# A change to a kernel

A Trainium2 kernel in raw Bass. Each change is traced through the code before it is run; then its result is given, and at the end why.

## The inputs

From the reference program:

~~~python
D_MODEL = 1024
BATCH = 1
SEQ = 256
DEPTH = 4
N_MIXERS = 3
EPS = 1e-6
SB_HEAD_DIM = 64
SB_HEADS = D_MODEL // SB_HEAD_DIM
Q_BLOCK = 128
CHUNK = 128
SG_WIDTH = D_MODEL
SG_GROUPS = 8
SG_HEAD_DIM = SG_WIDTH // SG_GROUPS
SSM_GROUP = 16
SSM_GROUPS = D_MODEL // SSM_GROUP
SSM_STATE = 64
DT_MIN = 1e-3
DT_MAX = 1e-1
D_FF = 2816
CONV_K = 3
N_A = (DEPTH + 2) // 3
N_B = (DEPTH + 1) // 3
N_C = DEPTH // 3
DEPTH_2 = 1
HEAD_DIM = 64
ROPE_DIM = HEAD_DIM // 4
ROPE_THETA = 500000.0
NORM_EPS = 1e-6
ATTN_SCALE = HEAD_DIM ** -0.5
NSA_HEADS = 8
NSA_GROUPS = 2
NSA_REP = NSA_HEADS // NSA_GROUPS
CMP_LEN = 32
CMP_STRIDE = 16
CMP_HIDDEN = 256
SEL_BLOCK = 64
SEL_TOPN = 8
WINDOW = 512
WIN_QBLOCK = 128
NSA_QCHUNK = 64
MOBA_HEADS = 8
MOBA_BLOCK = 256
MOBA_TOPK = 3
MOBA_QCHUNK = 16
PAD_MULT = 256
D_FF_2 = ((-(-8 * D_MODEL // 3)) + 255) // 256 * 256
PLE_DIM = 256
IN_COLS = sum(IN_SPLITS)
IN_CUTS = tuple(int(c) for c in np.cumsum(IN_SPLITS)[:-1])
def setup_inputs(seed=0):
    out = dict(first_inputs(seed))
    for name, value in second_inputs(seed + 1).items():
        if name != "x":
            out[name + "_2"] = value
    return out
def setup_inputs(seed=0):
    import zlib
    import numpy as np
    out = dict(_drawn_inputs(seed))
    spreads = {}
    factors = {'sg_norm_g': 2.926,
     'ssm_lam_re': 8.0,
     'ssm_log_dt': 2.749,
     'ssm_b_re': 3.601,
     'ssm_b_im': 3.583,
     'ssm_c_re': 3.63,
     'ssm_c_im': 3.501,
     'ffn_conv_b': 4.392,
     'nsa_q_gain_2': 6.33,
     'nsa_kc_gain_2': 8.0,
     'nsa_ks_gain_2': 8.0,
     'nsa_kw_gain_2': 8.0,
     'nsa_pe_k_2': 8.0,
     'nsa_pe_v_2': 3.957,
     'moba_q_gain_2': 6.347,
     'moba_k_gain_2': 7.138,
     'g_ple_2': 3.645}
    for name, (base, spread) in spreads.items():
        noise = np.random.default_rng([zlib.crc32(name.encode()), seed]).standard_normal(out[name].shape)
        drawn = base * np.exp(spread * noise) if base else spread * noise
        out[name] = __import__('jax').numpy.asarray(drawn.astype(out[name].dtype))
    for name, factor in factors.items():
        out[name] = (out[name] * factor).astype(out[name].dtype)
    return out
~~~

## The kernel

This version passes the check below. Parts that the changes do not touch are left out, as marked.

~~~python
from contextlib import ExitStack
import numpy as np
import concourse.bass as bass
from concourse import mybir
ALU = mybir.AluOpType
ACT_F = mybir.ActivationFunctionType
AX = mybir.AxisListType
F32 = mybir.dt.float32
F32R = mybir.dt.float32r
I32 = mybir.dt.int32
P = 128
T = 256
# ... lines 13 to 56 left out
class Signals:
    def __init__(self):
        self.handle, self.count, self.value, self.final = {}, {}, {}, False
    def up(self, name, *key, by=1):
        of = SEMAPHORE.get(name, name)
        n = self.count.get(of, 0) + by
        self.count[of] = n
        assert self.value.get((name, key), n if self.final else None) == (n if self.final else None), (name, key)
        self.value[name, key] = n
        return self.handle.get(of), by
    def on(self, name, *key):
        return SEMAPHORE.get(name, name), self.value[name, key] if self.final else 0
    def settle(self, handles):
        self.handle, self.count, self.final = handles, {}, True
class Nop:
    def then_inc(self, sem, by):
        return self
# ... lines 74 to 77 left out
    def wait_ge(self, name, value):
        if self.e is not None and self.seen.get(name, 0) < value:
            self.seen[name] = value
            self.e.wait_ge(self.sig.handle[name], value)
# ... lines 82 to 89 left out
    def tensor_tensor(self, *a, **k):
        return NOP if self.e is None else self.e.tensor_tensor(*a, **k)
    def tensor_scalar(self, *a, **k):
        return NOP if self.e is None else self.e.tensor_scalar(*a, **k)
    def scalar_tensor_tensor(self, *a, **k):
        return NOP if self.e is None else self.e.scalar_tensor_tensor(*a, **k)
# ... lines 96 to 111 left out
    def dma_start(self, *a, **k):
        return NOP if self.e is None else self.e.dma_start(*a, **k)
def carve(ar, off, *dims):
    n = int(np.prod(dims))
    v = ar[:, off:off + n]
    if len(dims) == 2:
        v = v.rearrange("p (a b) -> p a b", b=dims[1])
    elif len(dims) == 3:
        v = v.rearrange("p (a b c) -> p a b c", b=dims[1], c=dims[2])
    elif len(dims) == 4:
        v = v.rearrange("p (a b c d) -> p a b c d", b=dims[1], c=dims[2], d=dims[3])
    return v
# ... lines 124 to 141 left out
        up, dn = (A["ffn_w_up"][l], A["ffn_w_down"][l]) if l < 4 else (A["w_ffn_in_2"][0], A["w_ffn_out_2"][0])
# ... lines 143 to 145 left out
                    tile(("up", l, s, blk), rows(up, 0, 8, s * DFF + blk * 256, s * DFF + (blk + 1) * 256), 8, 256)
# ... lines 147 to 186 left out
class Net:
    def __init__(self, nc, A, out, stack):
        self.nc, self.A, self.out = nc, A, out
        self.sig = Signals()
        self.up, self.on = self.sig.up, self.sig.on
# ... lines 192 to 201 left out
        self.ar = sb("arena", [P, 10240])
        self.ar2 = sb("arena2", [P, 9216])
# ... lines 204 to 214 left out
        self.s5w = nc.dram_tensor("s5w", [8, P, 1024], F32, kind="Internal").ap()
# ... lines 216 to 218 left out
        self.jk = carve(self.ar, 8192, 2, D)
        self.cst = carve(self.ar2, 8192, 7, P)
        self.wsS = carve(self.ar2, 7168, 8, P)
        self.wsT = carve(self.ar2, 6144, 8, P)
# ... lines 223 to 230 left out
    def loads(self, sp):
        for i, (key, src, k, n) in enumerate(self.plan):
# ... lines 233 to 235 left out
            if i == 0:
                sp.dma_start(dst[:, 0:4, :], src[:, 0:4, :]).then_inc(*self.up("raw_first", by=16))
                sp.dma_start(dst[:, 4:8, :], src[:, 4:8, :]).then_inc(*self.up("raw0", 0, by=16))
            else:
                sp.dma_start(dst, src).then_inc(*self.up(f"raw{i % NRAW}", i, by=16))
            if key == ("gv", 1, 1):
                self.bias_rows(sp)
    def cut_hi(self, ac, key, ahead=NHL - 1):
# ... lines 244 to 259 left out
    def cut_lo(self, dv, key, ahead=NHL - 1):
# ... lines 261 to 368 left out
        po.affine_select(out=self.ident[:, :], in_=self.ident[:, :], compare_op=ALU.not_equal, fill=1.0, base=0,
                         pattern=[[-1, P]], channel_multiplier=1).then_inc(*self.up("const", "ident"))
        po.memset(self.nones[:, :], -1.0).then_inc(*self.up("const", "nones"))
        po.wait_ge(*self.on("const", "nones"))
        po.affine_select(out=self.ntri[:, :], in_=self.nones[:, :], compare_op=ALU.is_ge, fill=0.0, base=0,
                         pattern=[[-1, P]], channel_multiplier=1).then_inc(*self.up("const", "ntri"))
        po.memset(self.hpi[:, :], float(np.pi / 2)).then_inc(*self.up("const", "hpi"))
        po.memset(self.mhalf[:, :], -0.5).then_inc(*self.up("const", "mhalf"))
    def setup_sp(self, sp):
        xin = self.A["x"].rearrange("b (t p) d -> p (b t) d", p=P)
        for j in range(2):
            for t in range(2):
                c = slice(j * 512, (j + 1) * 512)
                sp.dma_start(self.x[:, t, c], xin[:, t, c]).then_inc(*self.up(f"x_in{t}{j}", by=16))
        pst = self.ar[:, 0:P]
        sp.dma_start(pst[0:64, :], self.A["norm_g"].rearrange("a b (k p) -> (a b k) p", p=P)).then_inc(*self.up("gains_in", by=16))
    def gains_pe(self, pe):
        pe.wait_ge(*self.on("gains_in"))
        pe.wait_ge(*self.on("const", "ident"))
        pe.transpose(self.B[0][:, 0:64], self.ar[0:64, 0:P], self.ident[0:64, 0:64]).then_inc(*self.up("gains_turned"))
# ... lines 389 to 403 left out
    def diag(self, st):
        return carve(self.ar, 2048, 2, P) if st == "second" else carve(self.ar, 8192, 2, P)
    def wait_x(self, e, st, t, j, half=False):
        if st == "stick0":
            e.wait_ge(*self.on(f"x_in{t}{j}"))
        elif half:
# ... lines 410 to 412 left out
    def norm_act(self, ac, st, gcol, more=None):
# ... lines 414 to 491 left out
    def conv_buf(self, blk):
        return carve(self.ar, (blk % 2) * 1024, 4, 256)
    def gate_buf(self, blk):
        return carve(self.ar, 2048 + (blk % 2) * 512, 2, 256)
    def prod_buf(self, blk):
        return carve(self.ar, 3072 + (blk % 2) * 512, 2, 256)
# ... lines 498 to 504 left out
                    w = self.tile(pe, "up", l, s, blk)
# ... lines 506 to 522 left out
    def ffn_act(self, ac, l, hook=None):
# ... lines 524 to 558 left out
    def ffn_dve(self, dv, l, nxt, hook=None):
# ... lines 560 to 597 left out
    def stick_bufs(self):
        m, w, ln = ([self.ar[:, o + 384 * i:o + 384 * i + 384] for i in range(n)] for o, n in ((6144, 4), (7680, 4), (9216, 2)))
        return carve(self.ar, 0, 8, 256), carve(self.ar, 2048, 8, 256), carve(self.ar, 4096, 2, D), (m, ln, w)
# ... lines 601 to 606 left out
    def stick_pe(self, pe, st, early=None):
# ... lines 608 to 649 left out
        def values(p):
# ... lines 651 to 657 left out
            elif 1 <= p < 5:
# ... lines 659 to 691 left out
    def stick_act(self, ac, st, early=None):
# ... lines 693 to 702 left out
        def fill(what, *key):
            if what == "proj":
                self.cut_hi(ac, ("proj", st, key[0]))
            elif what == "qk":
# ... lines 707 to 742 left out
    def stick_dve(self, dv, st, nxt, early=None):
# ... lines 744 to 786 left out
    def stick_pool(self, po, st, early=None):
# ... lines 788 to 802 left out
    def conv_rows_pool(self, po):
# ... lines 804 to 806 left out
        po.dma_start(cst[:, 0:4, :], cw[0:512, :].rearrange("(a r) p -> r a p", r=P)).then_inc(*self.up("cv_in0", by=16))
        po.dma_start(cst[0:16, 4, :], cw[512:528, :]).then_inc(*self.up("cv_in1", by=16))
        po.dma_start(cst[16:128, 4, :], cb[0:112, :]).then_inc(*self.up("cv_in2", by=16))
        po.dma_start(cst[0:64, 5, :], cb[112:176, :]).then_inc(*self.up("cv_in3", by=16))
        for i, name in enumerate(("g_mix_2", "g_ffn_2", "g_ple_2", "sg_norm_g", "ssm_d")):
            po.dma_start(cst[8 * i:8 * i + 8, 6, :], A[name].rearrange("a (k p) -> (a k) p", p=P)).then_inc(*self.up(f"g_in{i}", by=16))
        po.dma_start(cst[40:48, 6, :], A["final_norm_g"].rearrange("(k p) -> k p", p=P)).then_inc(*self.up("g_in5", by=16))
    def early_pool(self, po):
        def at(n):
            if n == 1:
                self.conv_rows_pool(po)
                po.dma_start(self.wsS, self.A["sg_w_s"][0].rearrange("g t s -> t g s")).then_inc(*self.up("ws_in", by=16))
# ... lines 819 to 862 left out
    def gating_bufs(self):
        return (carve(self.ar, 0, 8, 256), carve(self.ar, 2048, 2, D), carve(self.ar, 4096, 8, P), carve(self.ar, 5120, 2, D),
                [self.ar[:, 7168 + i * 256:7424 + i * 256] for i in range(3)])
    def bias_rows(self, sp):
# ... lines 867 to 869 left out
        sp.dma_start(bB.rearrange("p a b -> p (a b)"),
                     self.A["sg_b"].rearrange("a g t -> (a g t)").partition_broadcast(P)).then_inc(*self.up("bias_in", by=16))
# ... lines 872 to 974 left out
    def s5_views(self):
        v = [carve(self.ar2, 4608 + 32 * i, 32) for i in range(12)]
# ... lines 977 to 984 left out
        k["row"] = [self.ar2[0:32, 4096 + P * i:4096 + P * i + P] for i in range(4)]
        return k
    def s5_prep_bufs(self):
        a, a2 = self.ar, self.ar2
        return {"br": carve(a2, 5120, 32, 16), "bi": carve(a2, 5632, 32, 16), "Bp": a2[:, 0:4096].rearrange("p (q c i h) -> p q c i h", q=32, c=2, i=4),
                "bm": [carve(a2, 7168 + 512 * i, 32, 16) for i in range(4)], "T": carve(a, 4096, 32, 2, 64),
                "tm": [carve(a2, 2048 * i, 32, 64) for i in range(2)],
                "c": [carve(a, 4096 + 1024 * i, 8, 2, 64) for i in range(2)], "E0": [carve(a, 6144 + 1024 * i, 32, 32) for i in range(2)],
                "e0": [carve(a, 8192 + 512 * i, 32, 16) for i in range(2)], "em": [carve(t, 0, 32, 16) for t in (self.em, self.p2)],
                "TT": a[:, 4096:6144].rearrange("p (j q i n) -> p j q i n", j=4, q=4, i=4), "KP": carve(a2, 8192, 8, 4, 32), "DE": carve(a2, 8192, 8, 32),
                "KT": a[:, 9216:10240].rearrange("p (j d n) -> p j d n", j=8, d=4),
                "BM": [a[:, 6144 + 1024 * i:7168 + 1024 * i] for i in range(2)]}
    def s5_in(self):
        return self.ar2[:, 0:4096].rearrange("p (j q c s) -> p j q c s", j=8, q=4, c=2)
    def s5_out(self):
        return self.ar2[:, 4096:8192].rearrange("p (c q d h) -> p c q d h", c=2, q=32, d=4)
# ... lines 1001 to 1003 left out
    def s5_params_pool(self, po):
        k, b, A = self.s5_views(), self.s5_prep_bufs(), self.A
        row = k["row"]
        po.dma_start(row[0], A["ssm_lam_re"].rearrange("a (q g) p -> (a q) (g p)", g=2)).then_inc(*self.up("lam0", by=16))
        po.dma_start(row[1], A["ssm_lam_im"].rearrange("a (q g) p -> (a q) (g p)", g=2)).then_inc(*self.up("lam1", by=16))
        po.dma_start(row[3][:, 0:2], A["ssm_log_dt"].rearrange("a (q g) -> (a q) g", g=2)).then_inc(*self.up("lam2", by=16))
# ... lines 1010 to 1013 left out
        po.dma_start(b["br"], A["ssm_b_re"][0].rearrange("(q g) p h -> (g p) q h", g=2)).then_inc(*self.up("b_in0", by=16))
        po.dma_start(b["bi"], A["ssm_b_im"][0].rearrange("(q g) p h -> (g p) q h", g=2)).then_inc(*self.up("b_in1", by=16))
# ... lines 1016 to 1059 left out
        sq, p2 = carve(self.ar2, 4992, 2, 32), k["p2"]
# ... lines 1061 to 1079 left out
        po.dma_start(self.s5w.rearrange("j p n -> p j n")[:, :, 0:512],
                     self.ar[:, 4096:8192].rearrange("p (j n) -> p j n", j=8)).then_inc(*self.up("s5w_tab", by=16))
# ... lines 1082 to 1105 left out
    def s5_powers_pool(self, po):
        k, b, A = self.s5_views(), self.s5_prep_bufs(), self.A
        C4, em = self.s5_out(), b["em"]
        for c, name in enumerate(("ssm_c_re", "ssm_c_im")):
            for g in range(2):
                po.dma_start(b["c"][c][:, :, g, :], A[name][0].rearrange("(j a) h p -> (a h) j p", a=8)).then_inc(*self.up(f"c_in{2 * c + g}", by=16))
# ... lines 1112 to 1119 left out
        po.memset(self.ar[:, 4096:6144], 0.0).then_inc(*self.up("s5_zero"))
# ... lines 1121 to 1177 left out
    def s5_prep_act(self, ac, l):
# ... lines 1179 to 1187 left out
        def at1(blk):
            if blk + 1 in self.S5_B:
# ... lines 1190 to 1193 left out
                for hf in range(2):
                    j = 2 * (blk - self.S5_K - 1) + hf
                    ac.wait_ge(*(self.on("s5_turned", 1, blk, hf) if blk in self.S5_B else self.on("s5_turned", 1, self.S5_K, 0)))
                    for g in range(2):
                        ins = ac.activation(b["BM"][hf].rearrange("p (a g h) -> p a g h", a=32, g=2)[:, :, g, :],
                                            self.ar2[:, 512 * j:512 * j + 512].rearrange("p (a h) -> p a h", h=16), ACT_F.Copy, scale=par6[:, g:g + 1])
                    ins.then_inc(*self.up("s5_bm", blk + 1, hf))
            if blk in self.S5_TOEP:
# ... lines 1202 to 1210 left out
                ins.then_inc(*self.up("s5_toep", h, part))
                if part:
                    ac.wait_ge(*self.on("s5_toep", h, 1))
                    for jj in range(4):
                        ac.dma_start(self.s5w[4 * h + jj, :, 512:1024], b["TT"][:, jj, :, :, :].rearrange("p q i n -> p (q i n)")).then_inc(
                            *self.up(f"s5w_t{jj}", h, by=16))
        return at0 if l == 0 else at1
    def s5_prep_dve(self, dv, l):
        k, b = self.s5_views(), self.s5_prep_bufs()
        par, par6, nar6 = self.s5_masks()
        pi, eye = self.small("s5i", 4).bitcast(I32), self.small("s5eye", 32)
        def exponent(which):
            dv.wait_ge(*self.on("s5_exponent", which))
            dv.tensor_copy(k["ti"], k["t1"]).then_inc(*self.up("s5_int", which))
            dv.wait_ge(*self.on("s5_int", which))
            dv.tensor_scalar(k["ti"], k["ti"], 23, None, ALU.logical_shift_left).then_inc(*self.up("s5_scale", which))
        def at0(blk):
            if blk == 1:
                dv.wait_ge(*self.on("s5_turned", 0, 1, 0))
                dv.tensor_copy(self.ar2[:, 4608:4704], self.B[0][:, 0:96]).then_inc(*self.up("prep_out", 0, 1))
            if blk == 2:
                exponent("dt")
            if blk == 3:
                exponent("mag")
            if blk == 5:
                dv.wait_ge(*self.on("s5_den"))
                dv.reciprocal(k["den"], k["den"]).then_inc(*self.up("s5_rden"))
            if blk == 6:
                dv.wait_ge(*self.on("s5_iota"))
                dv.tensor_scalar(pi[:, 1:2], pi[:, 0:1], 4, 1, ALU.arith_shift_right, ALU.bitwise_and)
                dv.tensor_scalar(pi[:, 2:3], pi[:, 0:1], 6, 1, ALU.arith_shift_right, ALU.bitwise_and).then_inc(*self.up("s5_par", 0))
                dv.wait_ge(*self.on("s5_par", 0))
                dv.tensor_copy(par[:, 1:2], pi[:, 1:2])
                dv.tensor_copy(par6[:, 1:2], pi[:, 2:3]).then_inc(*self.up("s5_par", 1))
                dv.wait_ge(*self.on("s5_par", 1))
                dv.tensor_scalar(par[:, 0:1], par[:, 1:2], -1.0, 1.0, ALU.mult, ALU.add)
                dv.tensor_scalar(par6[:, 0:1], par6[:, 1:2], -1.0, 1.0, ALU.mult, ALU.add).then_inc(*self.up("s5_par", 2))
                dv.wait_ge(*self.on("s5_par", 2))
                dv.tensor_scalar(nar6, par6, -1.0, None, ALU.mult)
                dv.tensor_reduce(self.small("s5sel", 64), self.ident[:, :].rearrange("p (g s) -> p s g", g=2), AX.X, ALU.add)
                dv.tensor_reduce(eye, self.ident[:, :].rearrange("p (q n) -> p n q", q=4), AX.X, ALU.add).then_inc(*self.up("s5_par", 3))
        def at1(blk):
            banks = [self.B[2 * ((blk + 1) % 2) + i] for i in range(2)]
            if blk == 0:
                dv.wait_ge(*self.on("s5_par", 3))
            if blk in self.S5_B:
                for hf in range(2):
                    j = 2 * (blk - self.S5_B[0]) + hf
                    dv.wait_ge(*self.on("s5_turned", 1, blk, hf))
                    ins = dv.tensor_copy(self.ar2[:, 512 * j:512 * j + 512], banks[hf][:, :])
                ins.then_inc(*self.up("prep_out", 1, blk))
            if blk in self.S5_C:
                c = blk - 1
                for hf in range(2):
                    dv.wait_ge(*self.on("s5_turned", 1, blk, hf))
                    ins = dv.tensor_tensor(b["E0"][c][:, 16 * hf:16 * hf + 16, :].rearrange("p q (g h) -> p q g h", g=2),
                                           banks[hf][:, :].rearrange("p (q g h) -> p q g h", q=16, g=2),
                                           (nar6 if c else par6).unsqueeze(1).unsqueeze(3).to_broadcast([P, 16, 2, 16]), ALU.mult)
                ins.then_inc(*self.up("prep_out", 1, blk))
            if blk == self.S5_K:
                dv.wait_ge(*self.on("s5_turned", 1, blk, 0))
                bv = banks[0][:, :].rearrange("p (j i h) -> p j i h", j=8, i=4)
                for i in range(4):
                    ins = dv.tensor_tensor(b["KT"][:, :, 3 - i, :].rearrange("p j (g h) -> p j g h", g=2),
                                           bv[:, :, i, :].unsqueeze(2).to_broadcast([P, 8, 2, 16]),
                                           par.unsqueeze(1).unsqueeze(3).to_broadcast([P, 8, 2, 16]), ALU.mult)
                ins.then_inc(*self.up("prep_out", 1, blk))
                dv.wait_ge(*self.on("prep_out", 1, blk))
                dv.wait_ge(*self.on("s5_d"))
                dv.tensor_tensor(b["KT"][:, :, 0, :], b["KT"][:, :, 0, :], b["DE"], ALU.add).then_inc(*self.up("s5_kd"))
            if blk == self.S5_KP:
                dv.wait_ge(*self.on("s5_turned", 1, blk, 0))
                for hf in range(2):
                    ins = dv.tensor_copy(b["KP"][:, 4 * hf:4 * hf + 4, :, :].rearrange("p j q n -> p (j q n)"), banks[hf][:, :])
                ins.then_inc(*self.up("prep_out", 1, blk))
        return at0 if l == 0 else at1
    def s5_bufs(self):
        a = self.ar
        r = {"t": [carve(a, 6144 + 512 * i, 4, 2, 64) for i in range(2)], "z": [carve(a, 7168 + 512 * i, 4, 2, 64) for i in range(2)],
             "cz": [carve(a, 8192 + 512 * i, 4, 2, 64) for i in range(2)], "sz": [carve(a, 9216 + 512 * i, 4, 2, 64) for i in range(2)],
             "um": [a[:, 3072 + 512 * i:3584 + 512 * i].rearrange("p (g q c) -> p g q c", g=2, q=4) for i in range(2)]}
        return carve(a, 0, 8, 4, 64), a[:, 2048:2560].rearrange("p (a b) -> p a b", b=256), r
# ... lines 1293 to 1299 stand in the diff
        return [(t[:, 0:512] if j % 2 else self.ar[:, 5120 + 512 * c:5632 + 512 * c]).rearrange("p (a g h) -> p a g h", g=2, h=16)
                for c, t in enumerate((self.em, self.p2))]
    def glu_bank(self, hf, c, t):
        return self.B[4 - 4 * hf + 2 * t + c]
    def s5_pe(self, pe):
        U4, _, R = self.s5_bufs()
        B = self.B
        def u_slot(s):
            w = self.tile(pe, "su", s)
            if s >= 2:
                pe.wait_ge(*self.on("u_act", s - 2))
                pe.wait_ge(*self.on("u_dve", s - 2))
            if s == 0:
                ins = self.feat_major_pair(pe, w, B[4], "s5")
            else:
                for m in range(2):
                    ins = self.feat_major(pe, w, m, 8, B[4 + s % 2][:, m * 256:(m + 1) * 256], self.xh, self.xl)
            ins.then_inc(*self.up("tile", "su", s))
        def drive(j):
            pe.wait_ge(*self.on("u_masked" if j < 4 else "u_masked_act", j))
            pe.wait_ge(*self.on("prep_out", 1, self.S5_B[-1]))
            if j >= 2:
                pe.wait_ge(*self.on("bu", j - 2))
            for qq in range(4):
                for c in range(2):
                    for g in range(2):
                        o = B[j % 2][64 * g:64 * g + 64, (2 * qq + c) * 64:(2 * qq + c + 1) * 64]
                        ins = pe.matmul(o, self.s5_in()[:, j, qq, c, :], R["um"][j % 2][:, g, qq, :], start=True, stop=True)
            ins.then_inc(*self.up("drive", j))
        def read_out(j):
            toep, xc = self.s5_toep(j), self.s5_xc(j)
            cz, sz = R["cz"][j % 2], R["sz"][j % 2]
            def y(qq, i):
                return B[2 + (j // 2) % 2][32 * qq:32 * qq + 32, (j % 2) * 256:(j % 2) * 256 + 256].rearrange("p (c i) -> p c i", i=4)[:, :, i]
            if j >= 4:
                pe.wait_ge(*self.on("y_gelu", (j - 4) // 2))
            pe.wait_ge(*self.on(f"toep_in{j % 2}", j))
            for i in range(4):
# ... lines 1338 to 1346 stand in the diff
                        for qq in range(4):
                            ins = pe.matmul(y(qq, i)[:, 1:64], xc[c].rearrange("p a g h -> p a (g h)")[:, 4 * qq + i, :], src[:, qq, c, 0:63],
                                            start=False, stop=c == 1 and src is sz, skip_group_check=True)
            ins.then_inc(*self.up("y", j))
        def glu(hf, c, s):
            w = self.tile(pe, "glu", hf, c, s)
            if s == 0:
                if hf == 0:
                    pe.wait_ge(*self.on("u_act", 3))
                    pe.wait_ge(*self.on("u_dve", 3))
                else:
                    pe.wait_ge(*self.on("bu", 7))
            pe.wait_ge(*self.on("ol", "s5", 2 * s + 1))
            for t in range(2):
                if hf and s == 0 and t:
                    pe.wait_ge(*self.on("y_gelu", 3))
                for k in range(4):
                    kk, tt_ = 4 * s + k, slice(t * P, (t + 1) * P)
                    ins = self.mm3(pe, self.glu_bank(hf, c, t)[:, :], self.oh[:, kk, tt_], self.ol[:, kk, tt_], w[0][:, k, :], w[1][:, k, :],
                                   kk == 0, kk == 7)
                ins.then_inc(*(self.up("tile", "glu", hf, c, s) if t else self.up("glu_first", hf, c, s)))
        u_slot(0)
        u_slot(1)
        drive(0)
        drive(1)
        u_slot(2)
        drive(2)
        u_slot(3)
        drive(3)
        for j in range(8):
            read_out(j)
            if j < 4:
                drive(j + 4)
            if j in (4, 6):
                glu(0, (j - 4) // 2, 0)
        glu(1, 0, 0)
        glu(1, 1, 0)
        for hf in range(2):
            glu(hf, 1, 1)
            glu(hf, 0, 1)
    def s5_load_tab(self, ac, j):
        ac.wait_ge(*self.on("s5w_tab"))
        if j >= 3:
            ac.wait_ge(*self.on("drive", j - 1))
        else:
            ac.wait_ge(*self.on("s5_toep", 1, 1))
        ac.dma_start(self.s5_tab(j).rearrange("p q c t -> p (q c t)"), self.s5w[j, :, 0:512]).then_inc(*self.up(f"tab_in{j % 3}", j, by=16))
# ... lines 1394 to 1401 stand in the diff
        ac.wait_ge(*self.on("s5_e", 3, 1))
        if j >= 2:
            ac.wait_ge(*self.on("y", j - 2))
        for c in range(2):
            for g in range(2):
                ins = ac.activation(self.s5_xc(j)[c][:, :, g, :], self.s5_out()[:, c, 4 * j:4 * j + 4, :, :].rearrange("p q d h -> p (q d) h"),
                                    ACT_F.Copy, scale=par6[:, g:g + 1])
        ins.then_inc(*self.up("s5_xc", j))
    def s5_magnitudes(self, ac, j):
        _, par6, _ = self.s5_masks()
        mg, m4 = self.s5_mag(j), self.s5_views()["mag4"]
        ac.wait_ge(*(self.on("scan", j - 2) if j >= 2 else self.on("drive", j)))
        for c in range(2):
            ac.activation(mg[:, :, c, 1:64], m4[:, 4 * j:4 * j + 4].unsqueeze(2).to_broadcast([P, 4, 63]), ACT_F.Copy)
        ac.activation(mg[:, :, :, 0], par6[:, 0:1].unsqueeze(2).to_broadcast([P, 4, 2]), ACT_F.Copy, scale=0.0).then_inc(*self.up("s5_mag", j))
    def s5_masked(self, ac, j):
        U4, _, R = self.s5_bufs()
        par, _, _ = self.s5_masks()
        ac.wait_ge(*self.on("u_act", j // 2))
        ac.wait_ge(*self.on("u_dve", j // 2))
        ac.wait_ge(*self.on("drive", j - 2))
        for g in range(2):
            ins = ac.activation(R["um"][j % 2][:, g, :, :], U4[:, j, :, :], ACT_F.Copy, scale=par[:, g:g + 1])
        ins.then_inc(*self.up("u_masked_act", j))
    def s5_unfold(self, e, s, own):
        U4, _, _ = self.s5_bufs()
        e.wait_ge(*self.on("tile", "su", s))
        for qq in own:
            for i in range(4):
                src = self.B[4 + s % 2][32 * qq:32 * qq + 32, :].rearrange("p (m c i) -> p m c i", m=2, i=4)[:, :, :, i]
                dst = U4[32 * i:32 * i + 32, 2 * s:2 * s + 2, qq, :]
                ins = e.activation(dst, src, ACT_F.Copy) if own[0] == 0 else e.tensor_copy(dst, src)
        ins.then_inc(*self.up("u_act" if own[0] == 0 else "u_dve", s))
    def s5_act(self, ac):
        _, yT, R = self.s5_bufs()
        B = self.B
        def gelu(n):
            ac.wait_ge(*self.on("y", 2 * n + 1))
            if n:
                ac.wait_ge(*self.on("ol", "s5", n - 1))
            ac.activation(yT, B[2 + n % 2][:, :].rearrange("p (a b) -> p a b", b=256), ACT_F.Gelu_apprx_tanh).then_inc(*self.up("y_gelu", n))
            ac.wait_ge(*self.on("y_gelu", n))
            ac.activation(self.oh[:, 2 * n:2 * n + 2, :], yT, ACT_F.Copy).then_inc(*self.up("oh", "s5", n))
        for j in range(3):
            self.s5_load_tab(ac, j)
        for j in range(2):
            self.s5_load_toep(ac, j)
        self.cut_hi(ac, ("su", 0))
        self.s5_unfold(ac, 0, (0, 1))
        self.cut_hi(ac, ("su", 1))
        self.s5_expand(ac, 0)
        self.s5_unfold(ac, 1, (0, 1))
        self.s5_magnitudes(ac, 0)
        self.s5_magnitudes(ac, 1)
        self.cut_hi(ac, ("su", 2))
        self.s5_expand(ac, 1)
        self.s5_unfold(ac, 2, (0, 1, 2))
        self.s5_load_tab(ac, 3)
        self.cut_hi(ac, ("su", 3))
        self.s5_magnitudes(ac, 2)
        self.s5_masked(ac, 4)
        self.s5_unfold(ac, 3, (0, 1, 2))
# ... lines 1464 to 1474 stand in the diff
                self.s5_load_tab(ac, j + 5)
            if j < 4:
                self.s5_magnitudes(ac, j + 4)
            if j < 2:
                self.s5_masked(ac, j + 6)
            if j % 2 and j != 3:
                gelu(j // 2)
            if j == 4:
                self.cut_hi(ac, ("glu", 0, 0, 0))
            if j == 6:
                self.cut_hi(ac, ("glu", 0, 1, 0))
        self.cut_hi(ac, ("glu", 1, 0, 0))
        self.cut_hi(ac, ("glu", 1, 1, 0))
        for hf in range(2):
            self.cut_hi(ac, ("glu", hf, 1, 1))
            self.cut_hi(ac, ("glu", hf, 0, 1))
            for t in range(2):
                g = self.ar[:, 4096 + 512 * (2 * hf + t):4608 + 512 * (2 * hf + t)]
                ac.wait_ge(*(self.on("tile", "glu", hf, 1, 1) if t else self.on("glu_first", hf, 1, 1)))
                ac.activation(g, self.glu_bank(hf, 1, t)[:, :], ACT_F.Sigmoid).then_inc(*self.up("glu_gate", hf, t))
    def s5_pool(self, po):
        U4, _, R = self.s5_bufs()
        par, _, _ = self.s5_masks()
        for j in range(4):
            po.wait_ge(*self.on("u_act", j // 2))
            po.wait_ge(*self.on("u_dve", j // 2))
            if j >= 2:
                po.wait_ge(*self.on("drive", j - 2))
# ... lines 1503 to 1515 stand in the diff
        def turn_in(n):
            tab = self.s5_tab(n)
            t1, t2 = R["t"]
            bu = B[n % 2][:, :].rearrange("p (q c t) -> p q c t", q=4, c=2)
            c, s = (tab[:, :, i:i + 1, :].to_broadcast([P, 4, 2, 64]) for i in range(2))
            dv.wait_ge(*self.on("drive", n))
            dv.wait_ge(*self.on(f"tab_in{n % 3}", n))
            if n:
                dv.wait_ge(*self.on("z_in", n - 1))
            dv.tensor_tensor(t1, bu, c, ALU.mult)
            dv.tensor_tensor(t2, bu, s, ALU.mult).then_inc(*self.up("bu", n))
        def turned(n):
            z, (t1, t2) = R["z"][n % 2], R["t"]
# ... lines 1529 to 1535 stand in the diff
            z = R["z"][n % 2].rearrange("p q c t -> p (q c t)")
            dv.wait_ge(*self.on("z_in", n))
            dv.wait_ge(*self.on("s5_mag", n))
            dv.tensor_tensor_scan(z, self.s5_mag(n).rearrange("p q c t -> p (q c t)"), z, 0.0, ALU.mult, ALU.add).then_inc(*self.up("scan", n))
        def turn_out(n):
            dv.wait_ge(*self.on("scan", n))
# ... lines 1542 to 1548 stand in the diff
            dv.tensor_tensor(self.ol[:, 2 * n:2 * n + 2, :], yT, self.oh[:, 2 * n:2 * n + 2, :].bitcast(F32),
                             ALU.subtract).then_inc(*self.up("ol", "s5", n))
        self.cut_lo(dv, ("su", 0))
        self.s5_unfold(dv, 0, (2, 3))
        self.cut_lo(dv, ("su", 1))
        turn_in(0)
        self.s5_unfold(dv, 1, (2, 3))
        turned(0)
        turn_in(1)
        scan(0)
        turn_out(0)
        turned(1)
        self.s5_unfold(dv, 2, (3,))
        for n in range(2, 9):
            if n < 8:
                turn_in(n)
            scan(n - 1)
            turn_out(n - 1)
            if n < 8:
                turned(n)
            if n == 2:
                self.s5_unfold(dv, 3, (3,))
            if n == 3:
                self.cut_lo(dv, ("glu", 0, 0, 0), 0)
            if n == 5:
                low(0)
            if n == 6:
                low(1)
                self.cut_lo(dv, ("glu", 0, 1, 0), 0)
        self.cut_lo(dv, ("glu", 0, 0, 0))
        low(2)
        self.cut_lo(dv, ("glu", 0, 1, 0))
        low(3)
        self.cut_lo(dv, ("glu", 1, 0, 0))
        self.cut_lo(dv, ("glu", 1, 1, 0))
        for hf in range(2):
            self.cut_lo(dv, ("glu", hf, 1, 1))
            self.cut_lo(dv, ("glu", hf, 0, 1), 2 - hf)
            for t in range(2):
                g = self.ar[:, 4096 + 512 * (2 * hf + t):4608 + 512 * (2 * hf + t)]
                if hf and t:
                    self.sums_dve(dv, nxt, 0)
                dv.wait_ge(*self.on("glu_gate", hf, t))
                dv.wait_ge(*(self.on("tile", "glu", hf, 0, 1) if t else self.on("glu_first", hf, 0, 1)))
                dv.tensor_tensor(g, g, self.glu_bank(hf, 0, t)[:, :], ALU.mult).then_inc(*self.up("glu_prod", hf, t))
                xs = self.x[:, t, hf * 512:(hf + 1) * 512]
                dv.wait_ge(*self.on("glu_prod", hf, t))
                if hf and t:
                    self.diag_dve(dv, nxt, 0)
                    dv.tensor_tensor(xs[:, 0:256], xs[:, 0:256], g[:, 0:256], ALU.add).then_inc(*self.up("x_half", nxt))
                    dv.tensor_tensor(xs[:, 256:512], xs[:, 256:512], g[:, 256:512], ALU.add).then_inc(*self.up("x_new", nxt, 1, 1))
                else:
                    dv.tensor_tensor(xs, xs, g, ALU.add).then_inc(*self.up("x_new", nxt, t, hf))
        self.rstd(dv, nxt, 1)
    def nsa_views(self):
        a2 = self.ar2
        v = {"CM": carve(a2, 5632, 3, P), "CM2": carve(a2, 6016, 2, 16), "GG": carve(a2, 6048, 6, 64), "ROT": carve(a2, 6432, 2, 2, 8),
             "ROTC": carve(a2, 6464, 2, 8), "REP": carve(a2, 6480, 8, 16), "BDM": carve(a2, 6608, 8), "DUP": carve(a2, 6624, 2, P),
             "PE_T": carve(a2, 6880, 2, 16), "W2": carve(a2, 6912, 2, 2, 64), "PST": carve(a2, 7168, 2, P), "BD": carve(a2, 7424, 8, 64),
             "KC": carve(a2, 7936, 2, 64), "VC": carve(a2, 8064, 2, 64), "KCT": carve(a2, 5376, 32), "HID": carve(a2, 8208, 2, 2, 30),
             "SCR": carve(a2, 8336, 256), "PS": carve(a2, 8600, 2, 256), "FG": carve(self.ar, 6144, D), "FG2": carve(self.ar, 7168, D)}
        for name, n in (("iv", 8), ("an", 24), ("sn", 24), ("cs", 24), ("rt", 24), ("pf", 3)):
            v[name] = self.small(name, n)
        v["pi"] = self.small("pi", 3).bitcast(I32)
        return v
    def nsa_prep_pool(self, po):
        v, A = self.nsa_views(), self.A
        inv = np.float32(500000.0) ** (-np.arange(8, dtype=np.float32) / np.float32(8))
        CM, CM2, REP, BDM, GG = v["CM"], v["CM2"], v["REP"], v["BDM"], v["GG"]
        po.wait_ge(*self.on("x_new", "ffn3", 1, 1))
        for i in range(8):
            ins = po.memset(v["iv"][:, i:i + 1], float(inv[i]))
        ins.then_inc(*self.up("nsa_const", "iv"))
        po.memset(CM, 0.0)
        po.memset(CM2, 0.0)
        po.memset(REP[0:16, :, :], 0.0)
        po.memset(v["KC"][0:16, :, :], 0.0)
        po.memset(v["VC"][0:16, :, :], 0.0)
        po.memset(BDM, 1.0).then_inc(*self.up("nsa_const", "set"))
        po.wait_ge(*self.on("nsa_const", "set"))
        diag = CM[:, 0:3:2, :]
        po.affine_select(out=diag, in_=diag, compare_op=ALU.is_ge, fill=NEG, base=0, pattern=[[0, 2], [-1, P]], channel_multiplier=1)
        po.affine_select(out=CM2, in_=CM2, compare_op=ALU.is_ge, fill=NEG, base=-31, pattern=[[P, 2], [-16, 16]], channel_multiplier=1)
        po.affine_select(out=REP[0:16, :, :], in_=REP[0:16, :, :], compare_op=ALU.not_equal, fill=1.0, base=0,
                         pattern=[[0, 8], [-1, 16]], channel_multiplier=1)
        po.affine_select(out=BDM, in_=BDM, compare_op=ALU.is_ge, fill=0.0, base=0, pattern=[[-16, 8]],
                         channel_multiplier=1).then_inc(*self.up("nsa_const", "half"))
        po.wait_ge(*self.on("nsa_const", "half"))
        po.memset(CM2[:, :, 15:16], NEG)
        po.affine_select(out=BDM, in_=BDM, compare_op=ALU.is_ge, fill=0.0, base=15, pattern=[[16, 8]], channel_multiplier=-1)
# ... lines 1639 to 1642 left out
        for i, n in enumerate([g[0] for g in GAINS] + ["nsa_kc_gain_2"]):
            po.dma_start(GG[:, i, :], A[n].rearrange("a d -> (a d)").partition_broadcast(P)).then_inc(*self.up(f"gg_in{i}", by=16))
        for i, n in enumerate(("nsa_ck_w2_2", "nsa_cv_w2_2")):
            po.dma_start(v["W2"][:, i, :, :], A[n][0].rearrange("(k p) n -> p k n", p=P)).then_inc(*self.up(f"w2_in{i}", by=16))
        for i, n in enumerate(("nsa_pe_k_2", "nsa_pe_v_2")):
            po.dma_start(v["PST"][0:16, i, :], A[n][0].rearrange("(a l) d -> a (l d)", l=2)).then_inc(*self.up(f"pe_in{i}", by=16))
        po.dma_start(v["PS"], A["p_2"].rearrange("a b (t p) d -> p (a b t) d", p=P)).then_inc(*self.up("p_in", by=16))
        po.dma_start(v["FG"], A["final_norm_g"].partition_broadcast(P)).then_inc(*self.up("fg_in", by=16))
        pos = A["positions_2"]
        po.wait_ge(*self.on("pos_zero"))
        po.dma_start(v["pi"][:, 0:2], pos.rearrange("b (t p) -> p (b t)", p=P), allow_slow_non_contiguous=True).then_inc(*self.up("pos_in0", by=16))
        po.dma_start(v["pi"][0:15, 2:3], pos[:, 31:T:16].rearrange("b c -> c b"), allow_slow_non_contiguous=True).then_inc(*self.up("pos_in1", by=16))
# ... lines 1655 to 1736 left out
    def fn_junk(self, o):
        at = (0, 512, 1024, 1536, 1792, 2048)
        return self.ar[:, at[o]:at[o + 1]]
# ... lines 1740 to 1765 left out
    def mix_views(self):
        a, a2 = self.ar, self.ar2
        v = {"QK": carve(a, 0, 2, 28, 64), "VV": carve(a, 3584, 2, 12, 64), "GT": carve(a, 5120, 2, 24),
             "SQ": [carve(a, 5184 + 512 * i, 8, 64) for i in range(3)], "RSQ": carve(a, 6720, 2, 28), "RSC": carve(a, 6784, 4, 256), "RSN": carve(a2, 4608, 4, 192),
             "QT": carve(a2, 0, 14, 256), "KT2": carve(a2, 3584, 2, 2, 256), "kcv": carve(a, 9216, 2, 256),
             "fh": self.oh[:, :, :].rearrange("p a b -> p (a b)"), "fl": self.ol[:, :, :].rearrange("p a b -> p (a b)"),
             "HT": a2[0:30, 4096:4608], "GTF": a2[0:24, 5376:5632], "OA": carve(a, 5248, 2, 16, 64), "SC": carve(a, 9600, 2, 2, 4 * 16), "PC": carve(a, 9856, 2, P),
             "PB": [a[:, 7296 + 384 * i:7680 + 384 * i] for i in range(3)], "PTB": [a[:, 8448 + 384 * i:8832 + 384 * i] for i in range(3)],
             "GZ": [[carve(a, 2048 * br + 512 * s, 2, 256) if 4 * br + s < 7 else carve(a2, 3584, 2, 256) for s in range(4)] for br in range(2)]}
# ... lines 1775 to 1865 left out
    def attend_pe(self, pe, N, V):
# ... lines 1867 to 1961 left out
        for n in range(28):
# ... lines 1963 to 1966 left out
            elif n < 20:
# ... lines 1968 to 2012 left out
    def second_act(self, ac):
# ... lines 2014 to 2017 left out
        def squares(name, h0, n):
            bk = self.BLOCK_BANKS[name]
            ac.wait_ge(*self.on("tile", name, 1))
            for t in range(2):
# ... lines 2022 to 2029 left out
                elif name == "kvn":
# ... lines 2031 to 2046 left out
        ac.activation(V["fh"][:, 0:960], self.ar2[:, 4608:5568], ACT_F.Copy).then_inc(*self.up("fh_cut"))
# ... lines 2048 to 2148 left out
    def second_pool(self, po):
        N, V = self.nsa_views(), self.mix_views()
        for h0, n in ((12, 16), (0, 8), (8, 4)):
# ... lines 2152 to 2161 left out
            elif h0 == 0:
# ... lines 2163 to 2168 left out
    def second_dve(self, dv, nxt):
# ... lines 2170 to 2174 left out
        def heads(name, h0, n, t, gi):
# ... lines 2176 to 2182 left out
            elif name == "kvn":
# ... lines 2184 to 2219 left out
        dv.tensor_tensor(V["fl"][:, 0:960], self.ar2[:, 4608:5568], V["fh"][:, 0:960].bitcast(F32), ALU.subtract).then_inc(*self.up("fl_cut"))
# ... lines 2221 to 2265 left out
    def attend_dve(self, dv, N, V):
# ... lines 2267 to 2275 left out
        for n in range(29):
# ... lines 2277 to 2340 left out
            elif n < 20 and n % 2 == 0:
# ... lines 2342 to 2389 left out
    def ple_bufs(self):
        return carve(self.ar, 512, 2, D), carve(self.ar, 2560, 2, D)
# ... lines 2392 to 2458 left out
    def stores(self, sp):
        dst = self.out.rearrange("b (t p) d -> p (b t) d", p=P)
        for c in range(4):
            cc = slice(c * 256, (c + 1) * 256)
            for t in range(2):
                sp.wait_ge(*self.on("x_out", c, t))
                sp.dma_start(dst[:, t, cc], self.x[:, t, cc]).then_inc(*self.up("stored", c, t, by=16))
# ... lines 2466 to 2603 left out
~~~

## The check

Each version is built for the chip and then run in the instruction-level simulator with its race detector on. The run must end, and the outputs must be finite and agree with the reference within bounds. A version can fail by a data race, a semaphore race, a deadlock, NaN or inf, wrong values, a read of memory that it has not written, or a refusal by the build. The simulator fills memory that was never written with NaN and refuses most reads of bytes that still belong to an earlier tile.

## Change 1, to the kernel above

~~~diff
--- before.py
+++ after.py
@@ -1293,7 +1293,7 @@
     def s5_tab(self, j):
         return carve(self.ar if j == 2 else self.ar2, (8192, 8704, 2560)[j] if j < 3 else 512 * (j - 1), 4, 2, 64)
     def s5_toep(self, j):
-        return carve(self.ar, 4096 + 512 * (j % 2), 4, 4, 32)
+        return carve(self.ar if j % 5 in (0, 1, 4) else self.ar2, (4096, 4608, 8192, 8704, 2560)[j % 5], 4, 4, 32)
     def s5_mag(self, j):
         return carve(self.ar2, 512 * (j % 2), 4, 2, 64)
     def s5_xc(self, j):
@@ -1338,9 +1338,7 @@
                 for qq in range(4):
                     pe.matmul(y(qq, i), toep[:, qq, i, :], U4[:, j, qq, :], start=i == 0, stop=False, skip_group_check=True)
             pe.wait_ge(*self.on("s5_xc", j))
-            pe.wait_ge(*self.on("sz_re", j))
             pe.wait_ge(*self.on("cz", j))
-            pe.wait_ge(*self.on("sz_im", j))
             for c in range(2):
                 for src in (cz, sz):
                     for i in range(4):
@@ -1394,8 +1392,10 @@
     def s5_load_toep(self, ac, j):
         for jj in range(4):
             ac.wait_ge(*self.on(f"s5w_t{jj}", 1))
-        if j >= 2:
-            ac.wait_ge(*self.on("y", j - 2))
+        if j >= 5:
+            ac.wait_ge(*self.on("y", j - 5))
+        elif j >= 2:
+            ac.wait_ge(*self.on("cz", j - 2))
         ac.dma_start(self.s5_toep(j).rearrange("p q i n -> p (q i n)"), self.s5w[j, :, 512:1024]).then_inc(*self.up(f"toep_in{j % 2}", j, by=16))
     def s5_expand(self, ac, j):
         _, par6, _ = self.s5_masks()
@@ -1464,11 +1464,14 @@
         self.s5_load_tab(ac, 4)
         self.s5_magnitudes(ac, 3)
         self.s5_masked(ac, 5)
+        self.s5_load_toep(ac, 2)
         for j in range(8):
             if j == 3:
                 gelu(1)
-            if j < 6:
-                self.s5_load_toep(ac, j + 2)
+            if j < 2:
+                self.s5_load_toep(ac, j + 3)
+            if 1 <= j < 4:
+                self.s5_load_toep(ac, j + 4)
             if j < 6:
                 self.s5_expand(ac, j + 2)
             if j < 3:
@@ -1503,13 +1506,6 @@
             po.tensor_tensor(R["um"][j % 2].rearrange("p g q c -> p g (q c)"),
                              U4[:, j, :, :].rearrange("p q c -> p (q c)").unsqueeze(1).to_broadcast([P, 2, 256]),
                              par.unsqueeze(2).to_broadcast([P, 2, 256]), ALU.mult).then_inc(*self.up("u_masked", j))
-        for h in range(8):
-            po.wait_ge(*(self.on("z_in", h + 1) if h < 7 else self.on("cz", 7)))
-            po.wait_ge(*self.on("scan", h))
-            if h >= 2:
-                po.wait_ge(*self.on("y", h - 2))
-            po.tensor_tensor(R["sz"][h % 2][:, :, 1, :], R["z"][h % 2][:, :, 0, :], self.s5_tab(h)[:, :, 1, :],
-                             ALU.mult).then_inc(*self.up("sz_im", h))
     def s5_dve(self, dv, nxt):
         U4, yT, R = self.s5_bufs()
         mag4, B = self.s5_views()["mag4"], self.B
@@ -1529,7 +1525,6 @@
             dv.wait_ge(*self.on("bu", n))
             if n >= 2:
                 dv.wait_ge(*self.on("cz", n - 2))
-                dv.wait_ge(*self.on("sz_im", n - 2))
             dv.tensor_tensor(z[:, :, 0, :], t1[:, :, 0, :], t2[:, :, 1, :], ALU.add)
             dv.tensor_tensor(z[:, :, 1, :], t1[:, :, 1, :], t2[:, :, 0, :], ALU.subtract).then_inc(*self.up("z_in", n))
         def scan(n):
@@ -1542,7 +1537,8 @@
             if n >= 2:
                 dv.wait_ge(*self.on("y", n - 2))
             tab, z = self.s5_tab(n), R["z"][n % 2]
-            dv.scalar_tensor_tensor(R["sz"][n % 2][:, :, 0, :], z[:, :, 1, :], -1.0, tab[:, :, 1, :], ALU.mult, ALU.mult).then_inc(*self.up("sz_re", n))
+            dv.scalar_tensor_tensor(R["sz"][n % 2][:, :, 0, :], z[:, :, 1, :], -1.0, tab[:, :, 1, :], ALU.mult, ALU.mult)
+            dv.tensor_tensor(R["sz"][n % 2][:, :, 1, :], z[:, :, 0, :], tab[:, :, 1, :], ALU.mult)
             dv.tensor_tensor(R["cz"][n % 2], z, tab[:, :, 0:1, :].to_broadcast([P, 4, 2, 64]), ALU.mult).then_inc(*self.up("cz", n))
         def low(n):
             dv.wait_ge(*self.on("oh", "s5", n))
~~~

### Trace

1. The hunks, in order.
 - `s5_toep`: two slots (ar 4096, 4608) become five, by j%5: ar 4096, ar 4608, ar2 8192, ar2 8704, ar 2560, each 512 columns.
 - `read_out`: the waits on `sz_re` and `sz_im` go; `cz` stays.
 - `s5_load_toep`: the guard becomes `y` j-5 for j>=5 and `cz` j-2 for j = 2..4. The semaphore stays `toep_in{j % 2}`.
 - `s5_act`: load 2 is issued before the loop, loads 3 and 4 at j = 0 and 1, loads 5, 6 and 7 at j = 1, 2 and 3.
 - `s5_pool`: the `sz_im` loop goes.
 - `turned`: the `sz_im` wait goes.
 - `turn_out`: the imaginary half of sz is now computed on DVE, and the `sz_re` increment goes.

2. Slot overlap. `s5_tab` gives tab 0 = ar2 8192..8704, tab 1 = ar2 8704..9216, tab 2 = ar 2560..3072, tab 3 = ar2 1024..1536, and tab 7 ends at ar2 3584. So toep 2, 3 and 4 sit exactly on tabs 0, 1 and 2. The neighbours are yT at ar 2048..2560, um from ar 3072, xc from ar 5120 and `s5_out` at ar2 4096..8192; none overlap. Does the guard cover every reader of the tab? Tab n is read by `turn_in(n)` and by the three operations of `turn_out(n)`, all on DVE; the last carries `up("cz", n)`. The deleted Pool block was the only other printed reader. Loads 2, 3 and 4 wait for cz 0, 1 and 2, so the overwrite is ordered.

3. Slot reuse among toeps. toep 5 replaces toep 0, 6 replaces 1 and 7 replaces 2, with waits on y 0, y 1 and y 2. `up("y", j)` follows all matmuls of `read_out(j)`. The data slots hold.

4. The moved multiply. Its output is `R["sz"][n % 2][:, :, 1, :]`, shape [P,4,64]; z half 0 and tab half 1 have the same shape, all float32 SBUF over the same 128 partitions. `turn_out` begins with `dv.wait_ge(*self.on("scan", n))`, so z is final, and for n>=2 it waits y n-2 before sz is overwritten. `read_out` waits cz n. The two sz writes precede cz on DVE, which the Trainium skill calls strict FIFO with one datapath, and cz carries the increment. For z reuse, `turned(n)` waits cz n-2, which comes after both z reads. These removed waits are covered.

5. Load coverage and cycles. Loads 0 and 1 come first, then 2 before the loop, 3 at j=0, 4 and 5 at j=1, 6 at j=2, 7 at j=3: each once. Load 4 waits cz 2, which needs y 0; y 0 needs toep 0, xc 0 and cz 0, all issued earlier on ACT. It also needs scan 2, from mag 2, issued before the loop. Load 7 comes after `gelu(1)`, which waits y 3; toep 3 went out at j=0, xc 3 at j=1, and drive 6, ahead of `read_out(3)` on PE, uses `s5_masked(6)` from j=0. No cycle appears.

6. Semaphore values. `toep_in0` receives 16 from each of loads 0, 2, 4 and 6; the targets in `read_out` are 16, 32, 48, 64. `toep_in1` does the same for 1, 3, 5 and 7. In the old code load 2 waited y 0, and y 0 comes after PE's `wait_ge(*self.on(f"toep_in{j % 2}", j))` for j=0. So load 0 had posted all of its 16 before load 2 could start. Does the new guard also imply that?

7. Ancestors of load 2. ACT has by then executed `s5_load_tab(4)` (drive 3), `s5_magnitudes(3)` (scan 1), `s5_masked(5)` (u_act, u_dve, drive 3), and now cz 0. PE runs `drive(0)` to `drive(3)` before `read_out(0)`, so drive 3 says nothing of `toep_in0`. cz 0 follows `turn_in(0)`, `turned(0)`, scan 0 and mag 0; it involves `tab_in0`, not `toep_in0`, and `turn_out(0)` has no y wait because n<2. scan 1 has the same kind of ancestry through tab 1 and drive 1. Nothing printed on that path waits for load 0. Its only printed consumer wait is in `read_out(0)`, after drive 3, and the y wait in `s5_expand` for j=2 comes after load 2.

8. Can the common ACT queue close it? Loads 0 and 2 are both ACT DMAs. The Trainium skill's DMA page says completion is not FIFO per issuing engine, that a DMA's increments come from up to 16 engines finishing independently, and that two DMAs in flight on one semaphore can let a wait pass early. So PE's target 16 for j=0 can be met by some increments from load 0 and some from load 2. Then `pe.matmul(y(qq, i), toep[:, qq, i, :], ...)` may read part of toep 0 before it lands. This is a different-increments race on `toep_in0`.

9. The odd semaphore. Load 3 is issued at j=0 after cz 1, still ahead of `s5_expand(2)` with its y 0 wait. Load 1's landing is first observed in `read_out(1)`, later than y 0. So load 3 may share `toep_in1` with load 1 in flight, for target 16.

10. Later trips. At j=1 load 4 follows y 0 and cz 2, neither of which implies that load 2, read by `read_out(2)`, has landed; target 32 on `toep_in0` is exposed too. Load 5 follows y 0 while load 3 is observed only at `read_out(3)`. The same holds for load 6 against load 4 and load 7 against load 5, except that load 7 sits behind `gelu(1)` and its y 3, which still precedes `read_out(5)`.

11. The contrast with the tables confirms the shape. `tab_in{j % 3}` pairs tab 0 with tab 3; load 3 waits drive 2, drive 2 waits bu 0, and bu 0 follows DVE's wait on `tab_in0`. That ordering is what `toep_in` lost.

12. Weighing. Addresses, operand shapes and progress hold. The deeper prefetch keeps two semaphores alternating by parity while the new guards no longer prove the predecessor landed. The missing order is structural, present on every schedule from load 2 on, and is met first at the `toep_in0` wait of `read_out(0)`. Early data or wrong values would only be consequences. The forecast is a semaphore race report.

Verdict before the run: it fails with a semaphore race (chance of passing: 7 in 100).

### Result

The version failed with a semaphore race.

~~~text
SemaphoreRace: Activation (I-2138) increments semaphore 193:toep_in0 from 16 to 32 and is not ordered after PE (I-10750)'s wait for it >= 16, which can be met by Activation (I-2048) (incremented it to 16) and also by this update: on hardware the wait may pass after either.
~~~

## Trying a fix

Steps 7 to 10 found it: Activation's I-2138 is load 2, raising toep_in0 16 to 32; PE's I-10750 waits for load 0, incremented by I-2048. Four semaphores, with loads 5 to 7 behind `s5_expand`, order every reuse; five would add one name more.

~~~diff
--- before.py
+++ after.py
@@ -1334,5 +1334,5 @@
             if j >= 4:
                 pe.wait_ge(*self.on("y_gelu", (j - 4) // 2))
-            pe.wait_ge(*self.on(f"toep_in{j % 2}", j))
+            pe.wait_ge(*self.on(f"toep_in{j % 4}", j))
             for i in range(4):
                 for qq in range(4):
@@ -1397,5 +1397,5 @@
         elif j >= 2:
             ac.wait_ge(*self.on("cz", j - 2))
-        ac.dma_start(self.s5_toep(j).rearrange("p q i n -> p (q i n)"), self.s5w[j, :, 512:1024]).then_inc(*self.up(f"toep_in{j % 2}", j, by=16))
+        ac.dma_start(self.s5_toep(j).rearrange("p q i n -> p (q i n)"), self.s5w[j, :, 512:1024]).then_inc(*self.up(f"toep_in{j % 4}", j, by=16))
     def s5_expand(self, ac, j):
         _, par6, _ = self.s5_masks()
@@ -1471,8 +1471,8 @@
             if j < 2:
                 self.s5_load_toep(ac, j + 3)
+            if j < 6:
+                self.s5_expand(ac, j + 2)
             if 1 <= j < 4:
                 self.s5_load_toep(ac, j + 4)
-            if j < 6:
-                self.s5_expand(ac, j + 2)
             if j < 3:
                 self.s5_load_tab(ac, j + 5)
~~~

Loads 0 to 3 get separate semaphores. Load 4 follows y 0 from `s5_expand(2)`; loads 5, 6 and 7 now follow y 1, y 2 and y 3, each after PE's wait for the same semaphore's first count. No `s5_expand` needs a load that now comes after it, so progress should hold. Two added names replace `sz_re` and `sz_im`, though left-out lines may set the semaphore list or share names. A hidden second race is the other risk; a pass is likely. Chance of passing: 84 in 100.

The patched version passed the check.

The patched version passed in the simulator; it was not run on a chip. The patch cures the fault and adds more order than the slots need: with four names, load 5 waits for `y` 1 instead of `y` 0, and load 6 for `y` 2 instead of `y` 1. Load 7 already followed `y` 3 through `gelu(1)`, so its move adds no order that it needed. No run tested the four names and the moved loads apart.

## Why change 1 failed

The rule comes from the race check's message and the Trainium skill's DMA page: an increment that could meet another transfer's wait must be ordered after that wait, or after the increments that the wait counts. Before the change, `ac.wait_ge(*self.on("y", j - 2))` supplied that order, since each `y` follows PE's wait for its own load.

On a chip, the page reports stale data after a count filled partly by a later DMA's engine completions. For this kernel that is not run.

The trace in hindsight. Steps 6 to 8 decided it, and they hold.

Step 5 has one false clause: `cz` 0 is listed among things "all issued earlier on ACT", but `up("cz", n)` is in `turn_out` on DVE. Only toep 0 and xc 0 are issued on ACT; the finding of no cycle does not depend on it.

The further pairs of steps 9 and 10 follow from the same lines. In the patched version two loads still share each name, but four apart, and the later one follows the consumer's wait for the earlier one. The pass also bears out, in the simulator, the slot guards of steps 2 and 3 and the moved multiply of step 4, with loads 5 and 6 ordered more strictly than the change had them.

To carry over. When a change prefetches deeper by replacing a DMA's guard, check the completion semaphore as well as the buffer slot: each transfer whose increments could meet the consumer's wait for the previous transfer on the same semaphore must still be ordered after that wait, or after that transfer's own increments.
